# A change to a kernel

A Trainium2 kernel in raw Bass for eight cores. Each change is traced through the code before it is run; then its result is given, and at the end why.

## The inputs

From the reference program:

~~~python
D_MODEL = 1024
BATCH = 8
SEQ = 4096
DEPTH = 1
CONV_CH = D_MODEL // 2
CONV_K = 31
POOL_CH = D_MODEL // 2
POOL_WINDOWS = (2, 4, 8, 16)
N_POOL_GROUPS = len(POOL_WINDOWS)
POOL_GROUP_CH = POOL_CH // N_POOL_GROUPS
POOL_GROUP_OUT = D_MODEL // N_POOL_GROUPS
N_BRANCH = 2
COL_A_VAL = CONV_CH
COL_A_GATE = 2 * CONV_CH
COL_POOL = 2 * CONV_CH + POOL_CH
COL_GATE_A = COL_POOL + D_MODEL
IN_COLS = COL_POOL + N_BRANCH * D_MODEL
D_FF = ((8 * D_MODEL // 3 + 127) // 128) * 128
FFN_K = 3
ALPHA = (2.0 * DEPTH) ** 0.25
BETA = (8.0 * DEPTH) ** -0.25
LN_EPS = 1e-5
N_MOD = 6
def setup_inputs(seed: int = 0) -> dict:
    key = jax.random.key(seed)
    ks = jax.random.split(key, 24)
    f32 = jnp.float32
    L = DEPTH
    def nrm(k, shape, scale):
        return jax.random.normal(k, shape, f32) * scale
    def gain(k, shape):
        return 1.0 + 0.05 * jax.random.normal(k, shape, f32)
    return {
        "x": jax.random.normal(ks[0], (BATCH, SEQ, D_MODEL), f32),
        "c": jax.random.normal(ks[1], (BATCH, D_MODEL), f32),
        "w_ada": nrm(ks[2], (L, D_MODEL, N_MOD * D_MODEL), 0.5 * D_MODEL ** -0.5),
        "b_ada": nrm(ks[3], (L, N_MOD * D_MODEL), 0.02),
        "w_in": nrm(ks[4], (L, D_MODEL, IN_COLS), D_MODEL ** -0.5),
        "w_dw_a": nrm(ks[5], (L, CONV_K, CONV_CH), CONV_K ** -0.5),
        "b_dw_a": nrm(ks[6], (L, CONV_CH), 0.02),
        "ln_a_g": gain(ks[7], (L, CONV_CH)),
        "ln_a_b": nrm(ks[8], (L, CONV_CH), 0.02),
        "w_pw_a": nrm(ks[9], (L, CONV_CH, D_MODEL), BETA * CONV_CH ** -0.5),
        "w_pool": nrm(ks[10], (L, N_POOL_GROUPS, POOL_GROUP_CH, POOL_GROUP_OUT), BETA * POOL_GROUP_CH ** -0.5),
        "pool_scale": gain(ks[11], (L, D_MODEL)),
        "w_out": nrm(ks[12], (L, D_MODEL, D_MODEL), BETA * D_MODEL ** -0.5),
        "ln1_g": gain(ks[13], (L, D_MODEL)),
        "ln1_b": nrm(ks[14], (L, D_MODEL), 0.02),
        "w_up": nrm(ks[15], (L, D_MODEL, 2 * D_FF), BETA * D_MODEL ** -0.5),
        "w_dw_f": nrm(ks[16], (L, FFN_K, 2 * D_FF), FFN_K ** -0.5),
        "b_dw_f": nrm(ks[17], (L, 2 * D_FF), 0.02),
        "w_down": nrm(ks[18], (L, D_FF, D_MODEL), BETA * D_FF ** -0.5),
        "ln2_g": gain(ks[19], (L, D_MODEL)),
        "ln2_b": nrm(ks[20], (L, D_MODEL), 0.02),
    }
~~~

## The kernel

This version passes the check below. Parts that the changes do not touch are left out, as marked.

~~~python
import numpy as np
from contextlib import ExitStack
import concourse.bass as bass
import concourse.mybir as mybir
from concourse.bass_utils import run_bass_kernel_spmd
F32 = mybir.dt.float32
BF16 = mybir.dt.bfloat16
AF = mybir.ActivationFunctionType
ALU = mybir.AluOpType
P = 128
D = 1024
S = 4096
T = 512
NT = S // T
NSUB = T // P
KC = D // P
CONV_K = 31
DFF = 2816
NFF = DFF // P
ALPHA = 2.0 ** 0.25
EPS = 1e-5
NXS = 3
NY = 4
PAD = 31
C_BDWA = 0
C_LNAG = 4
C_LNAB = 8
C_PSC = 12
C_WDWF = 20
C_BDWF = 152
C_C = 196
C_RCNT = 204
C_BADA = 268
C_TAP = 316
NCOLS = 444
NDIR = 8
NCAST = 21
SB_BASE = 16512
SB_END = 229344
PAIRS = ((6, 7), (2, 3), (0, 1), (4, 5))
class Sig:
    def __init__(self, nc, es, name, per):
        self.sem = es.enter_context(nc.semaphore(name))
        self.per = per
    def at(self, it, k):
        return self.sem, it * self.per + k + 1
def build_nc(nt=NT):
    last = nt - 1
    nc = bass.Bass("TRN2", target_bir_lowering=False)
    def din(name, shape, dt=F32):
        return nc.dram_tensor(name, list(shape), dt, kind="ExternalInput").ap()
    def dmid(name, shape, dt):
        return nc.dram_tensor(name, list(shape), dt, kind="Internal").ap()
    x_d = din("x", [S, D])
    cols_d = din("cols", [P, NCOLS])
    ident_d = din("ident", [P, P + 32])
    wada_d = din("wada", [P, 6, KC * D])
    win_d = din("win", [P, 28 * D])
    wout_d = din("wout", [P, KC * D])
    wff_d = din("wff", [66 * P, D])
    wpw_d = din("wpw", [P, 4 * D])
    wpool_d = din("wpool", [P, D])
    lnv_d = din("lnv", [4, D])
    brow_d = din("brow", [1, D])
    out_d = nc.dram_tensor("out", [S, D], F32, kind="ExternalOutput").ap()
    wsc_d = dmid("wsc", [66 * P, D], BF16)
    x1_d = dmid("x1", [S, D], F32)
    h2_d = dmid("h2", [S, D], BF16)
    glu_d = dmid("glu", [4 * P, PAD + S], BF16)
    grow_d = dmid("grow", [1, D], F32)
    es = ExitStack()
    place = [SB_BASE]
    def at(name, off, shape, dt=F32):
        return nc.alloc_sbuf_tensor_at("sb_" + name, list(shape), dt, offset=off)
    def take(nbytes):
        off = place[0]
        place[0] += nbytes
        assert place[0] <= SB_END, place[0]
        return off
    def sb(name, shape, dt=F32):
        n = 4 if dt == F32 else 2
        for d in shape[1:]:
            n *= d
        return at(name, take((n + 31) // 32 * 32), shape, dt)
    cols = sb("cols", [P, NCOLS])
    identb = sb("identb", [P, P], BF16)
    ones_f = sb("ones_f", [P, P])
    modcols = sb("modcols", [P, 6, KC])
    s_bf = sb("s_bf", [P, KC], BF16)
    eps_t, lnt = sb("eps_t", [P, 1]), sb("lnt", [P, 4, NSUB])
    st1, mv1, rs1 = sb("st1", [P, NSUB, 2, 6]), sb("mv1", [P, NSUB, 2]), sb("rs1", [P, NSUB])
    st2, mv2, rs2 = st1, sb("mv2", [P, nt * NSUB, 2]), sb("rs2", [P, nt * NSUB])
    o_st0 = take(192)
    st0, mv0, rs0, nb0 = at("st0", o_st0, [P, NSUB, 2, 6]), sb("mv0", [P, NSUB, 2]), sb("rs0", [P, NSUB]), sb("nb0", [P, NSUB])
    stash = sb("stash", [P, 2 * NFF, 2])
# ... lines 96 to 102 left out
    UP_SLOT = (0, 1, 2, 3, 14, 15, 4, 5) + tuple(range(6, 14)) + (16, 17, 18, 19, 20, 21)
# ... lines 104 to 108 left out
    xr = [at("xr%d" % i, o_xr + 4096 * i, [P, D]) for i in range(NSUB)]
    xb = at("xb", o_xb, [P, NSUB, D], BF16)
    rg = at("rg", o_xb, [P, 4, KC, P], BF16)
    mg = at("mg", o_mg, [P, KC, T], BF16)
    wdn = at("wdn", o_wpool, [P, NFF, D], BF16)
    DN_PARTS = ((0, 1), (1, 5), (5, 13), (13, 14), (14, 17), (17, 22))
    hT = [at("hT0", o_h0, [P, KC, T], BF16), at("hT1", o_h1, [P, KC, T], BF16)]
    o_gs, o_r, o_y = take(4096), take(17280), take(8192)
    glu = at("glu", o_gs, [P, 4, T], BF16)
# ... lines 118 to 137 left out
    identf = at("identf", o_s, [P, P + 32])
    zeros = at("zeros", o_w, [P, 4, PAD], BF16)
    g1b = at("g1b", o_ln1, [P, D])
    s_rep = at("s_rep", o_ln1 + 4096, [P, KC, P], BF16)
    ada_a = at("ada_a", o_wout, [P, KC, KC, P], BF16)
    ada_b = at("ada_b", o_r, [P, KC, KC, P], BF16)
    x2 = [at("x2_%d" % i, o_y + 4096 * i, [P, D]) for i in range(2)]
    ps = es.enter_context(nc.psum_tensor("ps", [P, 8, 512], F32))
    def sig(name, per):
        return Sig(nc, es, name, per)
    q_cols, q_ident, q_ln1, q_ln2 = sig("q_cols", 16), sig("q_ident", 16), sig("q_ln1", 32), sig("q_ln2", 32)
    q_ada = [sig("q_ada%d" % p, 16) for p in range(3)]
    q_rg = sig("q_rg", 16)
    q_win = [sig("q_win%d" % m, 16) for m in range(14)]
    q_wpw, q_wpool = sig("q_wpw", 16), sig("q_wpool", 16)
    q_cast = sig("q_cast", 16)
    q_xr = [sig("q_xr%d" % i, 16) for i in range(NSUB)]
    q_x2 = [sig("q_x2_%d" % i, 16) for i in range(2)]
    q_zero = sig("q_zero", 16)
    q_glu = [sig("q_glu%d" % c, 16) for c in range(4)]
    q_tap = [sig("q_tap%d" % c, 64) for c in range(4)]
    q_x1 = [sig("q_x1_%d" % s, 16) for s in range(NSUB)]
    q_h2 = [sig("q_h2_%d" % i, 16) for i in range(2)]
    q_grow, q_gb, q_brow = sig("q_grow", 16), sig("q_gb", 16), sig("q_brow", 16)
    q_up = [sig("q_up%d" % n, 16) for n in range(NFF)]
    q_dn = [sig("q_dn%d" % i, 16) for i in range(len(DN_PARTS))]
    q_hl = sig("q_hl", 16 * KC)
    q_xs = [sig("q_xs%d" % i, 16) for i in range(NXS)]
    q_out = [sig("q_out%d" % i, 16) for i in range(NXS)]
    t_mod, t_rg = sig("t_mod", 1), sig("t_rg", 1)
    t_tr = sig("t_tr", 4)
    t_a1, t_p, t_conv, t_stat = sig("t_a1", 8), sig("t_p", 4), sig("t_conv", 4), sig("t_stat", 1)
    t_g, t_pw, t_o = sig("t_g", 16), sig("t_pw", 16), sig("t_o", 8)
    t_u, t_d = sig("t_u", 44), sig("t_d", 8)
    a_set = sig("a_set", 2)
    a_sig, a_ub, a_conv, a_ms, a_z = sig("a_sig", 4), sig("a_ub", 4), sig("a_conv", 8), sig("a_ms", 3), sig("a_z", 4)
    a_gate, a_xn, a_xn2 = sig("a_gate", 16), sig("a_xn", 4), sig("a_xn2", 4)
    a_ln1, a_ln2, a_ln0, a_lnf = sig("a_ln1", 2), sig("a_ln2", 2), sig("a_ln0", 4), sig("a_lnf", 8)
    a_ht = sig("a_ht", 8)
    a_mod, a_up, a_stash, a_gelu = sig("a_mod", 8), sig("a_up", 44), sig("a_stash", 44), sig("a_gelu", 22)
    v_wt, v_rep, v_mod, v_row, v_rg, v_fold = sig("v_wt", 4), sig("v_rep", 1), sig("v_mod", 1), sig("v_row", 2), sig("v_rg", 1), sig("v_fold", 8)
    v_glu, v_var, v_z, v_pool, v_gate = sig("v_glu", 4), sig("v_var", 1), sig("v_z", 8), sig("v_pool", 4), sig("v_gate", 16)
    v_sum = sig("v_sum", 6)
    v_res, v_ln1, v_ap, v_ln2, v_ln0 = sig("v_res", 8), sig("v_ln1", 12), sig("v_ap", 8), sig("v_ln2", 12), sig("v_ln0", 12)
    v_nb0, v_nb2 = sig("v_nb0", 2), sig("v_nb2", 1)
    v_u1, v_u2 = sig("v_u1", 44), sig("v_u2", 44)
    v_dm, v_dr, v_lnf, v_apf = sig("v_dm", 8), sig("v_dr", 8), sig("v_lnf", 12), sig("v_apf", 8)
    p_set, p_head, p_win, p_fix = sig("p_set", 3), sig("p_head", 1), sig("p_win", 10), sig("p_fix", 8)
    p_merge, p_carry, p_g, p_next = sig("p_merge", 8), sig("p_carry", 44), sig("p_g", 22), sig("p_next", 4)
    def u_col(base, j, ch):
        return cols[:, base + j * 44 + ch:base + j * 44 + ch + 1]
    def k_front(it):
        return it if it < 2 else 2 * it - 1
    def k_res(it):
        return 2 * it + 4 if it < last else 2 * last + 3
    def slot_here(s, k):
        return q_xr[s].sem, 16 * (k + 1)
    def pair_u(it, n):
        return PAIRS[(26 * it + n) % 4]
    def pair_d(it, s):
        return PAIRS[(26 * it + 22 + s) % 4]
    A, B, C, E = PAIRS
# ... lines 200 to 210 left out
    def pair_o(it, s):
        return (out_pair if it < last else out_pair_last)[s]
    def sync_program(e):
        def load_front(it, s):
            if it == 1:
                e.wait_ge(*a_xn.at(0, s))
            if it >= 3:
                e.wait_ge(*v_ln2.at(it - 3, 3 * s + 2))
                e.wait_ge(q_x1[s].sem, 16 * (it - 2))
            r0 = (it if it < nt else 0) * T + s * P
            e.dma_start(out=xr[s][:, :], in_=(x_d if it < nt else x1_d)[r0:r0 + P, :]).then_inc(q_xr[s].sem, 16)
        def load_third(s):
            if s < 2:
                e.wait_ge(*a_z.at(0, 2 * s + 1))
            else:
                e.wait_ge(*a_xn.at(2, s - 2))
            r0 = 2 * T + s * P
            e.dma_start(out=x2[s % 2][:, :], in_=x_d[r0:r0 + P, :]).then_inc(q_x2[s % 2].sem, 16)
        def load_out_weight(kc):
            s = kc % NSUB
            if kc < NSUB:
                e.wait_ge(*a_xn.at(1, s))
            else:
                e.wait_ge(*v_fold.at(0, s))
            e.dma_start(out=xr[s][:, :], in_=wout_d[:, kc * D:(kc + 1) * D]).then_inc(q_xr[s].sem, 16)
        def load_res(it, s):
            if it == 0:
                e.wait_ge(*v_fold.at(0, 4 + s))
            elif it < last:
                e.wait_ge(*a_xn.at(it + 2, s))
            else:
                e.wait_ge(*v_ln2.at(last - 1, 3 * s + 2))
                e.wait_ge(q_x1[s].sem, 16 * last)
            r0 = it * T + s * P
            e.dma_start(out=xr[s][:, :], in_=x_d[r0:r0 + P, :]).then_inc(q_xr[s].sem, 16)
        def load_taps(it, c):
            if it == 0 and c == 0:
                e.wait_ge(q_zero.sem, 16)
                e.wait_ge(*t_mod.at(1, 0))
            if it > 0:
                e.wait_ge(*t_conv.at(it - 1, c))
            e.wait_ge(q_glu[c].sem, 16 * (it + 1))
            for j in range(4):
                x0 = it * T + PAD - 28 - j
                e.dma_start(out=taps[32 * j:32 * j + 32, 4 * c:4 * c + 4, 0:540],
                            in_=glu_d[c * P:(c + 1) * P, x0:x0 + 540].rearrange("(g p) t -> p g t", g=4)).then_inc(
                    q_tap[c].sem, 16)
        def store_x1(it, s):
            r0 = it * T + s * P
            e.wait_ge(*v_ap.at(it, 2 * s + 1))
            e.dma_start(out=x1_d[r0:r0 + P, :], in_=xr[s][:, :]).then_inc(q_x1[s].sem, 16)
        def load_up(n):
            if n < 16:
                e.wait_ge(*t_g.at(last, 2 * (n - 8) + 1))
            elif n < 18:
                e.wait_ge(*t_pw.at(last, 15))
            else:
                e.wait_ge(*t_o.at(last, 7))
            e.dma_start(out=wup[n][:, :, :, :].rearrange("p w k c -> p w (k c)"),
                        in_=wsc_d[2 * n * P:(2 * n + 2) * P, :].rearrange("(w p) d -> p w d", p=P)).then_inc(
                q_up[n].sem, 16)
        e.dma_start(out=identf[:, :], in_=ident_d).then_inc(q_ident.sem, 16)
        e.dma_start(out=cols[:, :], in_=cols_d).then_inc(q_cols.sem, 16)
        for s in range(NSUB):
            load_front(0, s)
        e.wait_ge(*p_set.at(0, 2))
        e.dma_start(out=glu_d[:, 0:PAD].rearrange("(c p) t -> p c t", p=P), in_=zeros[:, :, :]).then_inc(q_zero.sem, 16)
        for s in range(NSUB):
            load_front(1, s)
        for it in range(nt):
            for c in range(4):
                load_taps(it, c)
            if it == 0:
                e.dma_start(out=g1b[:, :], in_=brow_d.broadcast_to([P, D])).then_inc(q_brow.sem, 16)
                for kc in range(NSUB):
                    load_out_weight(kc)
                for s in range(2):
                    load_third(s)
            if it == 1:
                for s in range(2, 4):
                    load_third(s)
                for kc in range(NSUB, KC):
                    load_out_weight(kc)
            if it > 0:
                for s in range(NSUB):
                    load_res(it - 1, s)
            if it == 1:
                e.wait_ge(*v_fold.at(0, 7))
                for i in range(2):
                    e.dma_start(out=ln1[:, i, :], in_=lnv_d[i:i + 1, :].broadcast_to([P, D])).then_inc(q_ln1.sem, 16)
            if 0 < it < last:
                store_x1(it - 1, 0)
                store_x1(it - 1, 1)
                load_front(it + 2, 0)
                store_x1(it - 1, 2)
                load_front(it + 2, 1)
                store_x1(it - 1, 3)
                load_front(it + 2, 2)
                load_front(it + 2, 3)
        e.wait_ge(q_cast.sem, 16 * NCAST)
        for n in (8, 9, 10, 11):
            load_up(n)
        store_x1(last - 1, 0)
        load_up(12)
        load_up(13)
        store_x1(last - 1, 1)
        load_res(last, 0)
        load_up(14)
        store_x1(last - 1, 2)
        load_res(last, 1)
        load_up(15)
        load_up(16)
        load_up(17)
# ... lines 324 to 326 left out
        def load_norm(it, s):
            if it > 1 and s < 2:
                e.wait_ge(q_out[s].sem, 16 * (2 * (it - 1) if s == 0 else it - 1))
            if s >= 2:
                e.wait_ge(*a_xn2.at(it - 1, s - 2))
            r0 = it * T + s * P
            e.wait_ge(q_x1[s].sem, 16 * (it + 1))
            e.dma_start(out=xs[s % 2][:, :], in_=x1_d[r0:r0 + P, :]).then_inc(q_xs[s % 2].sem, 16)
        def load_xs(it, s):
            if s < 2 and it < last:
                e.wait_ge(*a_xn2.at(it, 2 + s))
            if s < 2 and it == last:
                e.wait_ge(q_out[s].sem, 16 * (2 * it if s == 0 else it))
            if s == 2 and it < last:
                for h in range(2):
# ... lines 342 to 349 left out
        def store_h2(it, s):
            e.wait_ge(*a_xn2.at(it - 1, s))
            r0 = it * T + s * P
            e.dma_start(out=h2_d[r0:r0 + P, :], in_=xn2[:, s % 2, :]).then_inc(q_h2[s % 2].sem, 16)
        def load_h2(it):
            e.wait_ge(*t_u.at(it - 1, 43))
            for h in range(2):
                e.wait_ge(q_h2[h].sem, 32 * it)
            for kc in range(KC):
                e.dma_start(out=hT[0][:, kc, :], in_=h2_d[it * T:(it + 1) * T, kc * P:(kc + 1) * P],
                            transpose=True).then_inc(q_hl.sem, 16)
        def load_down(i):
            a, b = DN_PARTS[i]
            e.dma_start(out=wdn[:, a:b, :], in_=wsc_d[(44 + a) * P:(44 + b) * P, :].rearrange(
                "(c p) d -> p c d", p=P)).then_inc(q_dn[i].sem, 16)
        e.wait_ge(*p_merge.at(last, 7))
        e.dma_start(out=grow_d.rearrange("o (n p) -> p (o n)", p=P), in_=modcols[:, 5, :],
                    allow_slow_non_contiguous=True).then_inc(q_grow.sem, 16)
        load_norm(1, 0)
        load_norm(1, 1)
# ... lines 370 to 384 left out
        for s in range(NSUB):
            e.wait_ge(q_x1[s].sem, 16 * nt)
        e.wait_ge(*v_ln2.at(last, 11))
        load_down(2)
        store_h2(1, 2)
        store_h2(1, 3)
        for it in range(nt):
            if 0 < it < last:
                load_norm(it + 1, 0)
# ... lines 394 to 404 left out
            for s in range(NSUB):
# ... lines 406 to 408 left out
                if s == 0:
                    load_xs(it, 3)
        e.wait_ge(q_out[0].sem, 32 * nt)
        e.wait_ge(q_out[1].sem, 16 * nt)
        e.wait_ge(q_out[2].sem, 16 * nt)
    def tensor_program(e):
        free = {}
        def into(mm, b):
            if b in free:
                mm._wait_ge(*free[b])
        def mod_chunk(stage, b, col):
            for kc in range(KC):
                mm = e.matmul(ps[:, b, col:col + 1], lhsT=stage[:, kc, :], rhs=s_bf[:, kc:kc + 1],
                              start=(kc == 0), stop=(kc == KC - 1))
                if kc == 0:
                    into(mm, b)
            return mm
        def mod_vector(p, stage, b):
            e.wait_ge(q_ada[p].sem, 16)
            for n in range(KC):
                mm = mod_chunk(stage[:, n], b, n)
            mm.then_inc(t_mod.sem, 1)
            free[b] = v_mod.at(p, 0)
        def mod_rows(p, stage, pair):
            e.wait_ge(q_ada[p].sem, 16)
            e.wait_ge(*v_rep.at(0, 0))
            for h in range(2):
                e.wait_ge(*free[pair[h]])
                for kc in range(KC):
                    mm = e.matmul(ps[:, pair[h], :], lhsT=s_rep[:, kc, :], rhs=stage[:, 4 * h:4 * h + 4, kc, :],
                                  start=(kc == 0), stop=(kc == KC - 1))
                free[pair[h]] = v_row.at(0, h)
            mm.then_inc(t_mod.sem, 1)
        def mod_quad(m):
            e.wait_ge(q_rg.sem, 16 * (m + 1))
            for a in range(4):
                mm = mod_chunk(rg[:, a], bank_mod, a)
            mm.then_inc(t_rg.sem, 1)
            free[bank_mod] = v_rg.at(m, 0)
        def transposes(it):
            for q, b in enumerate(banks_tr):
                pb = ps[:, b, :].bitcast(BF16)
                if b in free:
                    e.wait_ge(*free[b])
                for a in range(2):
                    kc = 2 * q + a
                    for s in range(NSUB):
                        mm = e.transpose(pb[:, a * T + s * P:a * T + (s + 1) * P], xb[:, s, kc * P:(kc + 1) * P],
                                         identb[:, :])
                        if kc == 0:
                            mm._wait_ge(*a_xn.at(it, s))
                mm.then_inc(t_tr.sem, 1)
                free[b] = a_ht.at(it, 2 * q + 1)
        def proj(it, k, b, first=False):
            for kc in range(KC):
                if first:
                    e.wait_ge(*a_ht.at(it, kc))
                mm = e.matmul(ps[:, b, :], lhsT=win[:, k, kc, :], rhs=hT[it % 2][:, kc, :], start=(kc == 0),
                              stop=(kc == KC - 1))
                if kc == 0:
                    into(mm, b)
            return mm
        def conv(it, c, b):
            e.wait_ge(*free[b])
            e.wait_ge(q_tap[c].sem, 64 * (it + 1))
            for q in range(8):
                for g in range(4):
                    mm = e.matmul(ps[32 * g:32 * g + 32, b, :], lhsT=wt[:, q * 16 + 4 * c + g, :],
                                  rhs=taps[:, 4 * c + g, 28 - 4 * q:28 - 4 * q + T], start=(q == 0), stop=(q == 7),
                                  tile_position=(0, 32 * g))
            mm.then_inc(t_conv.sem, 1)
            free[b] = a_conv.at(it, 2 * c + 1)
        def stats(it):
            for b in C:
                e.wait_ge(*free[b])
            e.matmul(ps[:, bank_mean, :], lhsT=ones_f[:, :], rhs=nrm[0], start=True, stop=True)._wait_ge(*v_sum.at(it, 4))
            e.matmul(ps[:, bank_sq, :], lhsT=ones_f[:, :], rhs=nrm[2], start=True, stop=True)._wait_ge(
                *v_sum.at(it, 5)).then_inc(t_stat.sem, 1)
            free[bank_mean] = v_z.at(it, 3)
            free[bank_sq] = v_var.at(it, 0)
        def gate(it, j):
            pair = gate_pair[j]
            for w in range(2):
                if it == 0:
                    e.wait_ge(q_win[6 + j].sem, 16)
                proj(it, 12 + 2 * j + w, pair[w]).then_inc(t_g.sem, 1)
                free[pair[w]] = a_gate.at(it, 2 * j + w)
        def branches(it, j):
# ... lines 497 to 509 left out
            e.matmul(ps[:, bd, :], lhsT=wpool[:, g * 256 + (j % 2) * P:g * 256 + (j % 2) * P + P],
                     rhs=pooledT[:, g, :], start=True, stop=True)._wait_ge(
                *v_pool.at(it, g)).then_inc(t_pw.sem, 1)
            free[bd] = v_gate.at(it, 2 * j + 1)
        def mix_out(it, s):
            for h in range(2):
                b = pair_o(it, s)[h]
                for kc in range(KC):
                    if s == 0 and h == 0:
                        e.wait_ge(*p_merge.at(it, kc))
                        if it == 0:
                            e.wait_ge(*v_fold.at(0, kc))
                    mm = e.matmul(ps[:, b, :], lhsT=mg[:, kc, s * P:(s + 1) * P],
                                  rhs=wout[:, kc, h * 512:(h + 1) * 512], start=(kc == 0), stop=(kc == KC - 1))
                    if kc == 0:
                        into(mm, b)
                mm.then_inc(t_o.sem, 1)
                free[b] = v_res.at(it, 2 * s + h)
        e.wait_ge(*a_set.at(0, 1))
        e.wait_ge(*p_set.at(0, 2))
        mod_vector(0, ada_a, A[0])
        mod_vector(1, ada_b, A[1])
        transposes(0)
        for it in range(nt):
            for c in range(4):
                pair = glu_pair[c]
                if it == 0:
                    e.wait_ge(q_win[c].sem, 16)
                proj(it, 2 * c, pair[0], first=(c == 0)).then_inc(t_a1.sem, 1)
                free[pair[0]] = v_glu.at(it, c)
                proj(it, 2 * c + 1, pair[1]).then_inc(t_a1.sem, 1)
                free[pair[1]] = a_sig.at(it, c)
            for g in range(4):
                if it == 0:
                    e.wait_ge(q_win[4 + g // 2].sem, 16)
                proj(it, 8 + g, pool_bank[g]).then_inc(t_p.sem, 1)
                free[pool_bank[g]] = a_ub.at(it, g)
            if it == 1:
                mod_rows(2, ada_a, C)
            gate(it, 0)
            gate(it, 1)
            if it == 0:
                e.wait_ge(*v_wt.at(0, 3))
            for c in range(4):
                conv(it, c, conv_bank[c])
            transposes(it + 1)
            if it > 0:
                mix_out(it - 1, 0)
                mix_out(it - 1, 1)
            stats(it)
            if it > 0:
                mix_out(it - 1, 2)
                mix_out(it - 1, 3)
            gate(it, 2)
            if it == 0:
                e.wait_ge(q_wpw.sem, 16)
                e.wait_ge(q_wpool.sem, 16)
            branches(it, 0)
            branches(it, 1)
            gate(it, 3)
            branches(it, 2)
            gate(it, 4)
            branches(it, 3)
            gate(it, 5)
            branches(it, 4)
            gate(it, 6)
            branches(it, 5)
            gate(it, 7)
            if 1 <= it <= 6:
                mod_quad(it - 1)
            branches(it, 6)
            branches(it, 7)
        for it in range(nt):
            for n in range(NFF):
                if it == 0 and n == 2:
# ... lines 585 to 589 left out
                for w in range(2):
                    b = pair[w]
                    for kc in range(KC):
                        if n == 0 and w == 0:
                            e.wait_ge(*(a_ht.at(nt, kc) if it == 0 else a_mod.at(it - 1, kc)))
                        mm = e.matmul(ps[:, b, :], lhsT=wup[n][:, w, kc, :], rhs=hT[0][:, kc, :],
                                      start=(kc == 0), stop=(kc == KC - 1))
                        if kc == 0:
# ... lines 598 to 620 left out
                for h in range(2):
                    down(s, h, 0, NFF)
    def scalar_program(e):
        def rstd(sg, call, k, lnt, mv, rs, here):
            e.wait_ge(*here)
            e.activation(out=lnt, in_=mv, func=AF.Ln, bias=eps_t[:, 0:1], scale=1.0).then_inc(sg.sem, 1)
            e.activation(out=rs, in_=lnt, func=AF.Exp, scale=-0.5)._wait_ge(*sg.at(call, k)).then_inc(sg.sem, 1)
        def rows_ahead(it, s):
            return x2[s % 2] if it == 2 else xr[s]
        def rstd0(it, h):
            hs = slice(2 * h, 2 * h + 2)
            e.wait_ge(*v_ln0.at(it, 6 * h + 5))
            e.activation(out=lnt[:, 0, hs], in_=mv0[:, hs, 1], func=AF.Ln, bias=eps_t[:, 0:1], scale=1.0).then_inc(
                a_ln0.sem, 1)
            e.activation(out=rs0[:, hs], in_=lnt[:, 0, hs], func=AF.Exp, scale=-0.5)._wait_ge(
                *a_ln0.at(it, 2 * h)).then_inc(a_ln0.sem, 1)
        def rstd2(call, t0, t1):
            ts = slice(t0 * NSUB, t1 * NSUB)
            e.wait_ge(*v_ln2.at(t1 - 1, 11))
            e.activation(out=rs2[:, ts], in_=mv2[:, ts, 1], func=AF.Ln, bias=eps_t[:, 0:1], scale=1.0).then_inc(
                a_ln2.sem, 1)
            e.activation(out=rs2[:, ts], in_=rs2[:, ts], func=AF.Exp, scale=-0.5)._wait_ge(*a_ln2.at(call, 0)).then_inc(
                a_ln2.sem, 1)
        def normalise(it, s):
            if s == 0 and it >= 3:
                e.wait_ge(*t_rg.at(it - 3, 0))
            e.activation(out=xb[:, s, :], in_=rows_ahead(it, s)[:, :], func=AF.Identity, scale=rs0[:, s:s + 1],
                         bias=nb0[:, s:s + 1])._wait_ge(*v_nb0.at(it, s // 2)).then_inc(a_xn.sem, 1)
        def normalise_first(s):
            if s == 0:
                e.wait_ge(*t_rg.at(5, 0))
            e.wait_ge(*slot_here(s, k_front(nt)))
            e.activation(out=xb[:, s, :], in_=xr[s][:, :], func=AF.Identity, scale=rs2[:, s:s + 1],
                         bias=mv2[:, s, 0:1])._wait_ge(*v_nb2.at(0, 0)).then_inc(a_xn.sem, 1)
        def normalise2(it, s):
            r = it * NSUB + s
            k = (4 if s % 2 == 0 else 3) * (it - 1) + s // 2
            e.wait_ge(q_xs[s % 2].sem, 16 * (k + 1))
            if s < 2 and it > 1:
                e.wait_ge(q_out[2].sem, 16 * (it - 1))
            if s >= 2:
                e.wait_ge(q_h2[s % 2].sem, 32 * (it - 1) + 16)
            e.activation(out=xn2[:, s % 2, :], in_=xs[s % 2][:, :], func=AF.Identity, scale=rs2[:, r:r + 1],
                         bias=mv2[:, r, 0:1])._wait_ge(*v_nb2.at(0 if it < last - 1 else 1, 0)).then_inc(a_xn2.sem, 1)
        def modulate(it):
            p = 1 if it < nt else 4
            for kc in range(KC):
                q, a = divmod(kc, 2)
                e.activation(out=hT[it % 2][:, kc, :], in_=ps[:, banks_tr[q], :].bitcast(BF16)[:, a * T:(a + 1) * T],
                             func=AF.Identity, scale=modcols[:, p, kc:kc + 1], bias=modcols[:, p - 1, kc:kc + 1])._wait_ge(
                    *t_tr.at(it, q)).then_inc(a_ht.sem, 1)
        def conv_out(it, c):
            b = conv_bank[c]
            if it == 1 and c == 0:
                e.wait_ge(*a_xn.at(2, 3))
            bias = cols[:, C_BDWA + c:C_BDWA + c + 1]
            e.activation(out=yb[:, c, :], in_=ps[:, b, :], func=AF.Identity, bias=bias, scale=1.0)._wait_ge(
                *t_conv.at(it, c)).then_inc(a_conv.sem, 1)
            if c == 0:
                e.wait_ge(q_glu[0].sem, 16 * (it + 1))
                e.wait_ge(q_glu[1].sem, 16 * (it + 1))
            elif c == 1:
                e.wait_ge(q_glu[2].sem, 16 * (it + 1))
                e.wait_ge(q_glu[3].sem, 16 * (it + 1))
            else:
                e.wait_ge(*v_sum.at(it, 2 * c - 3))
            e.activation(out=nrm[2 if c == 0 else 3], in_=ps[:, b, :], func=AF.Square, bias=bias, scale=1.0).then_inc(
                a_conv.sem, 1)
        def store_glu(it, c):
            e.wait_ge(*v_glu.at(it, c))
            e.dma_start(out=glu_d[c * P:(c + 1) * P, PAD + it * T:PAD + (it + 1) * T], in_=glu[:, c, :]).then_inc(
                q_glu[c].sem, 16)
        def pool_in(it, g):
            if g == 0:
                e.wait_ge(*p_head.at(it, 0))
            e.activation(out=ub[:, g, 15:15 + T], in_=ps[:, pool_bank[g], :], func=AF.Copy)._wait_ge(
                *t_p.at(it, g)).then_inc(a_ub.sem, 1)
        def gates(it, j):
            pair = gate_pair[j]
            if j == 1 and it > 0:
                e.wait_ge(*p_merge.at(it - 1, 7))
            if j == 2:
                e.wait_ge(*v_z.at(it, 7))
            if j >= 3:
                e.wait_ge(*p_merge.at(it, j - 3))
            for w in range(2):
                e.activation(out=sc[:, 2 * (j % 3) + w, :], in_=ps[:, pair[w], :], func=AF.Sigmoid)._wait_ge(
                    *t_g.at(it, 2 * j + w)).then_inc(a_gate.sem, 1)
        e.wait_ge(q_ident.sem, 16)
        e.activation(out=identb[:, :], in_=identf[:, 0:P], func=AF.Copy).then_inc(a_set.sem, 1)
        e.wait_ge(q_cols.sem, 16)
        e.activation(out=s_bf[:, :], in_=cols[:, C_C:C_C + KC], func=AF.Silu).then_inc(a_set.sem, 1)
        e.wait_ge(*p_set.at(0, 2))
        for h in range(2):
# ... lines 715 to 717 left out
        e.wait_ge(*v_mod.at(1, 0))
        modulate(0)
        e.wait_ge(*v_wt.at(0, 3))
        for it in range(nt):
            for c in range(4):
                if it > 0 and c in (0, 2):
                    e.wait_ge(*p_merge.at(it - 1, 5 if c == 0 else 6))
                e.activation(out=sc[:, sig_slot[c], :], in_=ps[:, glu_pair[c][1], :], func=AF.Sigmoid)._wait_ge(
                    *t_a1.at(it, 2 * c + 1)).then_inc(a_sig.sem, 1)
                if c > 0:
                    store_glu(it, c - 1)
            pool_in(it, 0)
            store_glu(it, 3)
            for g in range(1, 4):
                pool_in(it, g)
            if it < last:
                for h in range(2):
                    if it != 1 or h == 1:
                        rstd0(it + 1, h)
            else:
                rstd2(0, 0, last - 1)
            for h in range(2):
                for s in (2 * h, 2 * h + 1):
                    if it == last:
                        normalise_first(s)
                    elif it != 1 or h == 1:
                        normalise(it + 1, s)
                gates(it, h)
            for c in range(4):
                conv_out(it, c)
            modulate(it + 1)
            e.activation(out=nrm[0], in_=ps[:, bank_mean, :], func=AF.Square)._wait_ge(
                *t_stat.at(it, 0)).then_inc(a_ms.sem, 1)
            e.activation(out=nrm[0], in_=nrm[0], func=AF.Ln, bias=eps_t[:, 0:1], scale=1.0)._wait_ge(
                *v_var.at(it, 0)).then_inc(a_ms.sem, 1)
            e.activation(out=nrm[1], in_=nrm[0], func=AF.Exp, scale=-0.5)._wait_ge(
                *a_ms.at(it, 1)).then_inc(a_ms.sem, 1)
            for c in range(4):
                e.activation(out=zT[:, c, :], in_=yb[:, c, :], func=AF.Silu,
                             scale=cols[:, C_LNAG + c:C_LNAG + c + 1], bias=cols[:, C_LNAB + c:C_LNAB + c + 1])._wait_ge(
                    *v_z.at(it, 4 + c)).then_inc(a_z.sem, 1)
            gates(it, 2)
            if it > 0:
                rstd(a_ln1, it - 1, 0, lnt[:, 1, :], mv1[:, :, 1], rs1[:, :], v_ln1.at(it - 1, 11))
            for j in range(3, KC):
                gates(it, j)
                if it == 0 and j == 5:
                    rstd0(2, 0)
                    for s in range(2):
                        normalise(2, s)
        norm_after = ((8, 10, 17, 19), (8, 10, 12, 14))
        def modulate2(it):
            for kc in range(KC):
                i = e.activation(out=hT[0][:, kc, :], in_=hT[0][:, kc, :], func=AF.Identity, scale=modcols[:, 4, kc:kc + 1],
                                 bias=modcols[:, 3, kc:kc + 1])
                if kc == 0:
                    i._wait_ge(q_hl.sem, 16 * KC * it)
                i.then_inc(a_mod.sem, 1)
        def gelu(it, n):
            e.wait_ge(*v_u2.at(it, 2 * n + 1))
            if it > 0:
                e.wait_ge(*p_carry.at(it - 1, 2 * n + 1))
            e.activation(out=yg[n % NY], in_=yg[n % NY],
                         func=AF.Gelu_apprx_tanh).then_inc(a_gelu.sem, 1)
        for it in range(nt):
            for n in range(NFF):
                for w in range(2):
                    ch = w * NFF + n
                    b = pair_u(it, n)[w]
                    if w == 0 and n >= NY:
                        e.wait_ge(*p_g.at(it, n - NY))
                    if w == 0 and n == 0 and 0 < it:
                        e.wait_ge(*p_next.at(it - 1, 3))
                    if it == 0 and w == 0 and n < 2:
                        e.wait_ge(*p_merge.at(last, 7))
                    e.activation(out=(yv, yg)[w][n % NY], in_=ps[:, b, :], func=AF.Identity,
                                 scale=u_col(C_WDWF, 2, ch), bias=cols[:, C_BDWF + ch:C_BDWF + ch + 1])._wait_ge(
                        *t_u.at(it, 2 * n + w)).then_inc(a_up.sem, 1)
                    e.activation(out=stash[:, ch, :], in_=ps[:, b, T - 2:T], func=AF.Copy).then_inc(a_stash.sem, 1)
                if n > 0:
                    gelu(it, n - 1)
                if it == 0 and n == 3:
                    rstd(a_ln1, last, 0, lnt[:, 1, :], mv1[:, :, 1], rs1[:, :], v_ln1.at(last, 11))
                if it == 0 and n == 16:
                    rstd2(1, last - 1, nt)
                if it < last and n in norm_after[it > 0]:
                    normalise2(it + 1, norm_after[it > 0].index(n))
# ... lines 805 to 809 left out
    def vector_program(e):
        def row_stats(sg, call, s, rows, st, mv):
            for a in range(2):
                e.bn_stats(out=st[:, s, a, :], in_=rows[:, a * 512:(a + 1) * 512]).then_inc(sg.sem, 1)
            e.bn_aggr(out=mv, in_=st[:, s, :, :].rearrange("p a b -> p (a b)"))._wait_ge(
                *sg.at(call, 3 * s + 1)).then_inc(sg.sem, 1)
        def front_stats(it, s):
            if it == 2:
                e.wait_ge(q_x2[s % 2].sem, 16 * (s // 2 + 1))
            else:
                e.wait_ge(*slot_here(s, k_front(it)))
            row_stats(v_ln0, it, s, x2[s % 2] if it == 2 else xr[s], st0, mv0[:, s, :])
        def shift0(it, h):
            hs = slice(2 * h, 2 * h + 2)
            e.scalar_tensor_tensor(out=nb0[:, hs], in0=mv0[:, hs, 0], scalar=-1.0, in1=rs0[:, hs], op0=ALU.mult,
                                   op1=ALU.mult)._wait_ge(*a_ln0.at(it, 2 * h + 1)).then_inc(v_nb0.sem, 1)
        def shift2(call, t0, t1):
            ts = slice(t0 * NSUB, t1 * NSUB)
            e.scalar_tensor_tensor(out=mv2[:, ts, 0], in0=mv2[:, ts, 0], scalar=-1.0, in1=rs2[:, ts], op0=ALU.mult,
                                   op1=ALU.mult)._wait_ge(*a_ln2.at(call, 1)).then_inc(v_nb2.sem, 1)
        def apply_rows(sg, call, s, rows, mv, rs, gain, bias):
            e.scalar_tensor_tensor(out=rows[:, :], in0=rows[:, :], scalar=mv[:, s, 0:1], in1=gain,
                                   op0=ALU.subtract, op1=ALU.mult).then_inc(sg.sem, 1)
            e.scalar_tensor_tensor(out=rows[:, :], in0=rows[:, :], scalar=rs[:, s:s + 1], in1=bias,
                                   op0=ALU.mult, op1=ALU.add)._wait_ge(*sg.at(call, 2 * s)).then_inc(sg.sem, 1)
            e.wait_ge(*sg.at(call, 2 * s + 1))
        def mix_res(it, s):
            rows = xr[s]
            e.wait_ge(*slot_here(s, k_res(it)))
            for h in range(2):
                hs = slice(h * 512, (h + 1) * 512)
                e.scalar_tensor_tensor(out=rows[:, hs], in0=rows[:, hs], scalar=ALPHA, in1=ps[:, pair_o(it, s)[h], :],
                                       op0=ALU.mult, op1=ALU.add)._wait_ge(*t_o.at(it, 2 * s + h)).then_inc(v_res.sem, 1)
        def mix_norm(it, s):
            e.wait_ge(*v_res.at(it, 2 * s + 1))
            row_stats(v_ln1, it, s, xr[s], st1, mv1[:, s, :])
        def mix_apply(it, s):
            if s == 0:
                e.wait_ge(*a_ln1.at(it, 1))
                if it == 0:
                    e.wait_ge(q_ln1.sem, 32)
            apply_rows(v_ap, it, s, xr[s], mv1, rs1, ln1[:, 0, :], ln1[:, 1, :])
        def mix_stats(it, s):
            row_stats(v_ln2, it, s, xr[s], st2, mv2[:, it * NSUB + s, :])
        def mod_out(p, b):
            i = e.scalar_tensor_tensor(out=modcols[:, p, :], in0=ps[:, b, 0:KC], scalar=1.0 if p == 1 else 0.0,
                                       in1=cols[:, C_BADA + 8 * p:C_BADA + 8 * p + 8], op0=ALU.add, op1=ALU.add)
            i._wait_ge(*t_mod.at(p, 0)).then_inc(v_mod.sem, 1)
        def mod_quad_out(m):
            p, n = 3 + m // 2, 4 * (m % 2)
            e.scalar_tensor_tensor(out=modcols[:, p, n:n + 4], in0=ps[:, bank_mod, 0:4], scalar=1.0 if p == 4 else 0.0,
                                   in1=cols[:, C_BADA + 8 * p + n:C_BADA + 8 * p + n + 4], op0=ALU.add,
                                   op1=ALU.add)._wait_ge(*t_rg.at(m, 0)).then_inc(v_rg.sem, 1)
        def gate_glu(it, c):
            b = glu_pair[c][0]
            e.wait_ge(*a_sig.at(it, c))
            e.tensor_tensor(out=glu[:, c, :], in0=ps[:, b, :], in1=sc[:, sig_slot[c], :], op=ALU.mult)._wait_ge(
                *t_a1.at(it, 2 * c)).then_inc(v_glu.sem, 1)
        def gate_products(it, j):
            bc, bd = branch_pair[j]
            q = 2 * (j % 3)
            e.wait_ge(*a_gate.at(it, 2 * j + 1))
            e.tensor_tensor(out=sc[:, q, :], in0=ps[:, bc, :], in1=sc[:, q, :], op=ALU.mult)._wait_ge(
                *t_pw.at(it, 2 * j)).then_inc(v_gate.sem, 1)
            e.scalar_tensor_tensor(out=sc[:, q + 1, :], in0=ps[:, bd, :], scalar=cols[:, C_PSC + j:C_PSC + j + 1],
                                   in1=sc[:, q + 1, :], op0=ALU.mult, op1=ALU.mult)._wait_ge(
                *t_pw.at(it, 2 * j + 1)).then_inc(v_gate.sem, 1)
        def fold(kc):
            e.wait_ge(*slot_here(kc % NSUB, 2 + kc // NSUB))
            e.tensor_tensor(out=wout[:, kc, :], in0=xr[kc % NSUB][:, :], in1=g1b[:, :], op=ALU.mult).then_inc(
                v_fold.sem, 1)
        def presum(it, c):
            e.wait_ge(*a_conv.at(it, 2 * c + 1))
            if c == 1:
                e.tensor_tensor(out=nrm[0], in0=yb[:, 0, :], in1=yb[:, 1, :], op=ALU.add).then_inc(v_sum.sem, 1)
                e.tensor_tensor(out=nrm[2], in0=nrm[2], in1=nrm[3], op=ALU.add).then_inc(v_sum.sem, 1)
            else:
                e.tensor_tensor(out=nrm[0], in0=nrm[0], in1=yb[:, c, :], op=ALU.add)._wait_ge(
                    *v_sum.at(it, 2 * c - 4)).then_inc(v_sum.sem, 1)
                e.tensor_tensor(out=nrm[2], in0=nrm[2], in1=nrm[3], op=ALU.add)._wait_ge(
                    *v_sum.at(it, 2 * c - 3)).then_inc(v_sum.sem, 1)
        def pool_out(it, g):
            src = win2[g % 2]
            e.wait_ge(*p_win.at(it, (g + 1) * (g + 2) // 2 - 1))
            e.scalar_tensor_tensor(out=pooledT[:, g, :], in0=src[:, 15:15 + T], scalar=1.0 / (2 << g),
                                   in1=ub[:, g, 15:15 + T], op0=ALU.mult, op1=ALU.subtract).then_inc(v_pool.sem, 1)
# ... lines 896 to 909 left out
        mod_out(1, A[1])
        for it in range(nt):
            ahead = it + 1
            gate_glu(it, 0)
# ... lines 914 to 936 left out
            if it < last:
                for h in range(2):
                    if it != 1 or h == 1:
                        shift0(ahead, h)
            else:
                shift2(0, 0, last - 1)
            pool_out(it, 2)
# ... lines 944 to 960 left out
            for c in range(4):
                e.tensor_tensor(out=yb[:, c, :], in0=yb[:, c, :], in1=ps[:, bank_mean, :], op=ALU.subtract).then_inc(
                    v_z.sem, 1)
            e.wait_ge(*a_ms.at(it, 2))
            for c in range(4):
                e.tensor_tensor(out=yb[:, c, :], in0=yb[:, c, :], in1=nrm[1], op=ALU.mult)._wait_ge(
                    *v_z.at(it, c)).then_inc(v_z.sem, 1)
            if it > 0:
                mix_res(it - 1, 2)
# ... lines 970 to 972 left out
            for j in range(KC):
# ... lines 974 to 982 left out
                if 1 <= it <= 6 and j == 6:
                    mod_quad_out(it - 1)
        for it in range(nt):
            for n in range(NFF):
                for w in range(2):
# ... lines 988 to 1005 left out
                if it == 0 and n == 17:
                    shift2(1, last - 1, nt)
            if it == 0:
                e.wait_ge(q_ln2.sem, 32)
                e.wait_ge(q_gb.sem, 16)
            for s in range(NSUB):
                pair = pair_d(it, s)
                i = s % NXS
                rows = xs[i]
                here = (4 * it + (2 if it < last else 0), 3 * it + (2 if it < last else 0), it, 4 * it + (3 if it < last else 1))[s]
                for h in range(2):
                    b = pair[h]
# ... lines 1018 to 1028 left out
    def gpsimd_program(e):
        cast = [0]
        def cast_ffn(count):
            for k in range(cast[0], min(cast[0] + count, NCAST)):
                i = k + NDIR
                e.dma_start(out=wsc_d[2 * i * P:(2 * i + 2) * P, :], in_=wff_d[2 * i * P:(2 * i + 2) * P, :]).then_inc(
                    q_cast.sem, 16)
            cast[0] += count
        def load_ada(p, stage):
            e.dma_start(out=stage[:, :, :, :].rearrange("p n k c -> p (n k c)"), in_=wada_d[:, p, :]).then_inc(
                q_ada[p].sem, 16)
        def load_quad(m):
            p, n = 3 + m // 2, 4 * (m % 2)
            e.dma_start(out=rg[:, :, :, :].rearrange("p n k c -> p (n k c)"),
                        in_=wada_d[:, p, n * D:(n + 4) * D]).then_inc(q_rg.sem, 16)
        def load_up(n):
            e.dma_start(out=wup[n][:, :, :, :].rearrange("p w k c -> p w (k c)"),
                        in_=wff_d[2 * n * P:(2 * n + 2) * P, :].rearrange("(w p) d -> p w d", p=P)).then_inc(
                q_up[n].sem, 16)
        def load_down(i):
            a, b = DN_PARTS[i]
            e.dma_start(out=wdn[:, a:b, :], in_=wff_d[(44 + a) * P:(44 + b) * P, :].rearrange(
                "(c p) d -> p c d", p=P)).then_inc(q_dn[i].sem, 16)
        def load_in(m):
            e.dma_start(out=win[:, 2 * m:2 * m + 2, :, :].rearrange("p n k c -> p (n k c)"),
                        in_=win_d[:, 2 * m * D:(2 * m + 2) * D]).then_inc(q_win[m].sem, 16)
# ... lines 1055 to 1072 left out
        for it in range(nt):
            k0 = 0
            for g in range(4):
                e.wait_ge(*a_ub.at(it, g))
                for k in range(g + 1):
                    sh, lo = 1 << k, (2 << k) - 1
                    dst = win2[k % 2]
                    a = ub[:, g, :] if k == 0 else win2[(k - 1) % 2]
                    if k > 0:
                        e.wait_ge(*p_win.at(it, k0 - 1))
# ... lines 1083 to 1087 left out
                                    op=ALU.add).then_inc(p_win.sem, 1)
                    k0 += 1
                if it == 0:
                    n = (2 << g) - 1
                    src = win2[g % 2]
                    e.wait_ge(*p_win.at(0, k0 - 1))
                    e.tensor_tensor(out=src[:, 15:15 + n], in0=src[:, 15:15 + n],
                                    in1=cols[:, C_RCNT + g * 16:C_RCNT + g * 16 + n], op=ALU.mult)._wait_ge(
                        *v_pool.at(0, g)).then_inc(p_fix.sem, 1)
                    e.tensor_tensor(out=pooledT[:, g, 0:n], in0=src[:, 15:15 + n], in1=ub[:, g, 15:15 + n],
                                    op=ALU.subtract)._wait_ge(*p_fix.at(0, 2 * g)).then_inc(p_fix.sem, 1)
            if it < last:
                e.wait_ge(*v_pool.at(it, 3))
                if it == 0:
                    e.wait_ge(*p_fix.at(0, 7))
                e.tensor_copy(out=ub[:, :, 0:15], in_=ub[:, :, T:T + 15]).then_inc(p_head.sem, 1)
            if it == last:
                e.wait_ge(*t_a1.at(last, 7))
                for n in range(4):
                    load_up(n)
                e.wait_ge(*t_p.at(last, 3))
                for n in (6, 7):
                    load_up(n)
                e.wait_ge(*t_conv.at(last, 3))
                for n in (4, 5):
                    load_up(n)
                e.wait_ge(*t_tr.at(nt, 3))
                load_down(4)
            if 1 <= it <= 6:
                e.wait_ge(*v_z.at(it, 7))
                load_quad(it - 1)
            for j in range(KC):
                q = 2 * (j % 3)
                if 0 < it < last and j in (1, 3, 5, 7) and (it > 1 or j > 3):
                    cast_ffn(1)
                if it > 0 and j == 0:
                    e.wait_ge(*t_o.at(it - 1, 7))
                e.tensor_tensor(out=mg[:, j, :], in0=sc[:, q, :], in1=sc[:, q + 1, :], op=ALU.add)._wait_ge(
                    *v_gate.at(it, 2 * j + 1)).then_inc(p_merge.sem, 1)
        for it in range(nt):
            def product(n):
                e.wait_ge(*v_u2.at(it, 2 * n))
                if it > 0:
                    e.wait_ge(*p_carry.at(it - 1, 2 * n))
                    if n == 0:
                        e.wait_ge(*t_d.at(it - 1, 7))
                e.tensor_tensor(out=gT[:, n, :], in0=yg[n % NY], in1=yv[n % NY], op=ALU.mult)._wait_ge(
                    *a_gelu.at(it, n)).then_inc(p_g.sem, 1)
            if it > 0:
                e.wait_ge(*p_next.at(it - 1, 3))
            for n in range(NFF):
                if it > 0:
                    for w in range(2):
                        y = (yv, yg)[w][n % NY][:, 0:2]
                        e.tensor_tensor(out=y, in0=y, in1=carry[:, w * NFF + n, :], op=ALU.add)._wait_ge(
                            *v_u2.at(it, 2 * n + w)).then_inc(p_carry.sem, 1)
# ... lines 1144 to 1168 left out
def _colmajor(v, nchunk):
    return np.ascontiguousarray(v.reshape(nchunk, P).T)
def _prep_shared(w_ada, b_ada, w_in, w_dw_a, b_dw_a, ln_a_g, ln_a_b, w_pw_a, w_pool, pool_scale, w_out,
# ... lines 1172 to 1190 left out
    def chunk_cols(wm, n):
        return wm[:, n * P:(n + 1) * P].reshape(KC, P, P).transpose(1, 0, 2).reshape(P, KC * P)
# ... lines 1193 to 1212 left out
    ident = np.concatenate([np.eye(P, dtype=f), np.tile(np.eye(32, dtype=f), (4, 1))], axis=1)
# ... lines 1214 to 1237 left out
~~~

## The check

Each version is built for the chip and then run in the instruction-level simulator with its race detector on. The run must end, and the outputs must be finite and agree with the reference within bounds. A version can fail by a data race, a semaphore race, a deadlock, NaN or inf, wrong values, a read of memory that it has not written, or a refusal by the build. The simulator fills memory that was never written with NaN and refuses most reads of bytes that still belong to an earlier tile.

## Change 1, to the kernel above

~~~diff
--- before.py
+++ after.py
@@ -66,6 +66,7 @@
     wsc_d = dmid("wsc", [66 * P, D], BF16)
     x1_d = dmid("x1", [S, D], F32)
     h2_d = dmid("h2", [S, D], BF16)
+    xn_d = dmid("xn", [T, D], BF16)
     glu_d = dmid("glu", [4 * P, PAD + S], BF16)
     grow_d = dmid("grow", [1, D], F32)
     es = ExitStack()
@@ -161,6 +162,7 @@
     q_grow, q_gb, q_brow = sig("q_grow", 16), sig("q_gb", 16), sig("q_brow", 16)
     q_up = [sig("q_up%d" % n, 16) for n in range(NFF)]
     q_dn = [sig("q_dn%d" % i, 16) for i in range(len(DN_PARTS))]
+    q_xn, q_ht = sig("q_xn", 16), sig("q_ht", 16 * KC)
     q_hl = sig("q_hl", 16 * KC)
     q_xs = [sig("q_xs%d" % i, 16) for i in range(NXS)]
     q_out = [sig("q_out%d" % i, 16) for i in range(NXS)]
@@ -280,6 +282,10 @@
         for it in range(nt):
             for c in range(4):
                 load_taps(it, c)
+            e.wait_ge(*a_xn.at(it + 1, 3))
+            if it > 0:
+                e.wait_ge(q_ht.sem, 16 * KC * it)
+            e.dma_start(out=xn_d.rearrange("(s p) d -> p s d", p=P), in_=xb[:, :, :]).then_inc(q_xn.sem, 16)
             if it == 0:
                 e.dma_start(out=g1b[:, :], in_=brow_d.broadcast_to([P, D])).then_inc(q_brow.sem, 16)
                 for kc in range(NSUB):
@@ -294,6 +300,10 @@
             if it > 0:
                 for s in range(NSUB):
                     load_res(it - 1, s)
+            e.wait_ge(q_xn.sem, 16 * (it + 1))
+            for kc in range(KC):
+                e.dma_start(out=hT[(it + 1) % 2][:, kc, :], in_=xn_d[:, kc * P:(kc + 1) * P], transpose=True).then_inc(
+                    q_ht.sem, 16)
             if it == 1:
                 e.wait_ge(*v_fold.at(0, 7))
                 for i in range(2):
@@ -552,7 +562,6 @@
                 e.wait_ge(*v_wt.at(0, 3))
             for c in range(4):
                 conv(it, c, conv_bank[c])
-            transposes(it + 1)
             if it > 0:
                 mix_out(it - 1, 0)
                 mix_out(it - 1, 1)
@@ -644,6 +653,8 @@
         def normalise(it, s):
             if s == 0 and it >= 3:
                 e.wait_ge(*t_rg.at(it - 3, 0))
+            if it == 2 and s == 0:
+                e.wait_ge(q_xn.sem, 16)
             e.activation(out=xb[:, s, :], in_=rows_ahead(it, s)[:, :], func=AF.Identity, scale=rs0[:, s:s + 1],
                          bias=nb0[:, s:s + 1])._wait_ge(*v_nb0.at(it, s // 2)).then_inc(a_xn.sem, 1)
         def normalise_first(s):
@@ -662,12 +673,19 @@
                 e.wait_ge(q_h2[s % 2].sem, 32 * (it - 1) + 16)
             e.activation(out=xn2[:, s % 2, :], in_=xs[s % 2][:, :], func=AF.Identity, scale=rs2[:, r:r + 1],
                          bias=mv2[:, r, 0:1])._wait_ge(*v_nb2.at(0 if it < last - 1 else 1, 0)).then_inc(a_xn2.sem, 1)
+        def modulate_rows(it):
+            p = 1 if it < nt else 4
+            for kc in range(KC):
+                i = e.activation(out=hT[it % 2][:, kc, :], in_=hT[it % 2][:, kc, :], func=AF.Identity,
+                                 scale=modcols[:, p, kc:kc + 1], bias=modcols[:, p - 1, kc:kc + 1])
+                if kc == 0:
+                    i._wait_ge(q_ht.sem, 16 * KC * it)
+                i.then_inc(a_ht.sem, 1)
         def modulate(it):
-            p = 1 if it < nt else 4
             for kc in range(KC):
                 q, a = divmod(kc, 2)
                 e.activation(out=hT[it % 2][:, kc, :], in_=ps[:, banks_tr[q], :].bitcast(BF16)[:, a * T:(a + 1) * T],
-                             func=AF.Identity, scale=modcols[:, p, kc:kc + 1], bias=modcols[:, p - 1, kc:kc + 1])._wait_ge(
+                             func=AF.Identity, scale=modcols[:, 1, kc:kc + 1], bias=modcols[:, 0, kc:kc + 1])._wait_ge(
                     *t_tr.at(it, q)).then_inc(a_ht.sem, 1)
         def conv_out(it, c):
             b = conv_bank[c]
@@ -745,7 +763,6 @@
                 gates(it, h)
             for c in range(4):
                 conv_out(it, c)
-            modulate(it + 1)
             e.activation(out=nrm[0], in_=ps[:, bank_mean, :], func=AF.Square)._wait_ge(
                 *t_stat.at(it, 0)).then_inc(a_ms.sem, 1)
             e.activation(out=nrm[0], in_=nrm[0], func=AF.Ln, bias=eps_t[:, 0:1], scale=1.0)._wait_ge(
@@ -761,6 +778,8 @@
                 rstd(a_ln1, it - 1, 0, lnt[:, 1, :], mv1[:, :, 1], rs1[:, :], v_ln1.at(it - 1, 11))
             for j in range(3, KC):
                 gates(it, j)
+                if j == 4:
+                    modulate_rows(it + 1)
                 if it == 0 and j == 5:
                     rstd0(2, 0)
                     for s in range(2):
@@ -1111,10 +1130,10 @@
                 e.wait_ge(*t_conv.at(last, 3))
                 for n in (4, 5):
                     load_up(n)
-                e.wait_ge(*t_tr.at(nt, 3))
+                e.wait_ge(q_xn.sem, 16 * nt)
                 load_down(4)
             if 1 <= it <= 6:
-                e.wait_ge(*v_z.at(it, 7))
+                e.wait_ge(q_xn.sem, 16 * (it + 1))
                 load_quad(it - 1)
             for j in range(KC):
                 q = 2 * (j % 3)
~~~

### Trace

1. The diff, in order.
 - New DRAM buffer `xn_d` [512, 1024] BF16.
 - New semaphores `q_xn` (16 per trip) and `q_ht` (16*8 = 128 per trip).
 - Sync, after `load_taps`: a wait on `a_xn.at(it + 1, 3)`, a wait on `q_ht` when it > 0, and a store of `xb` to `xn_d`.
 - Sync, after `load_res`: a wait on `q_xn`, then eight transposing DMAs into `hT[(it + 1) % 2]`.
 - Tensor: `transposes(it + 1)` leaves the loop; `transposes(0)` stays.
 - Scalar: `normalise(2, 0)` gains a `q_xn` wait; `modulate_rows` is added; `modulate` has p fixed to 1; the loop call of `modulate` goes; `modulate_rows(it + 1)` runs after `gates(it, 4)`.
 - Gpsimd: `load_down(4)` and `load_quad` wait on `q_xn` instead of `t_tr` and `v_z`.

2. Operands and shapes of the new path. `xb` is [128, 4, 1024] and `xn_d.rearrange("(s p) d -> p s d", p=P)` has the same shape, with partitions in dim 0 on the SBUF side. Each transpose reads [512, 128] BF16 and writes [128, 512] in SBUF from the sync queue. The Trainium skill's DMA page requires a 2-byte dtype, an SBUF destination and HWDGE for this form; all three hold. Only sync issues transposes in the printed lines, so the warning about two transposing streams does not bite here. Legality is settled for what is printed.

3. Is `xn_d` overwritten while transposes still read it? The store of trip it waits for `q_ht` at 128*it, which is every transpose of trip it-1. At it = 1 that is 128, and at it = 7 it is 896. The transposes wait for `q_xn` at 16*(it+1), the full increment of that trip's store. Both directions are ordered.

4. Do the transposes overwrite `hT` before its readers finish? At trip it they write `hT[(it + 1) % 2]`, whose last readers are the projections of trip it-1, ending with gate 7. Sync has passed `a_xn.at(it + 1, 3)`. For that increment, scalar has already run `gates(it - 1, 7)`, which waits for `t_g.at(it - 1, 15)`. At it = 3 that is t_g 48, the end of trip 2. The readers are finished. For it = 0, whatever else shares `o_h1` is set in lines left out, so no claim is made there.

5. `xb` reuse. `normalise(2, 0)` in trip 0 would overwrite rows the first store reads; the added `e.wait_ge(q_xn.sem, 16)` covers it. `rg` lies over `xb`; `load_quad(it - 1)` waits for `q_xn` 16*(it+1), so trip 1 waits for 32, the second store. `normalise(3, 0)` waits for `t_rg.at(0, 0)`, which follows that load. `load_down(4)` waits for 128, the eighth store. These places hold.

6. Counts after the removals. `t_tr` is now incremented 4 times, by `transposes(0)`, and `modulate(0)` waits for at most 4. `a_ht` still receives 8 per call: 8 from `modulate(0)`, then 8 per `modulate_rows`. Projections at trip it wait for `a_ht` 8*it + kc + 1, and for it > 0 `modulate_rows(it)` comes in the previous trip. The printed waits on `t_tr` all have a producer.

7. Trip 0 of the sync queue, run by hand. The taps wait for `q_glu` 16, which scalar's stores provide. The wait `a_xn.at(1, 3)` is a_xn >= 8: `normalise(0, ·)` gives 4 and `normalise(1, 0..3)` gives 8. Its inputs are `load_front(1, s)`, issued before the loop. The `xn_d` store goes out. `load_out_weight(0..3)` waits for a_xn 5 to 8, already met. `load_third(0)` and `load_third(1)` wait for `a_z` 2 and 4, which scalar reaches before `gates(0, 2)`, needing nothing later from sync. Then `q_xn` 16 and the transposes take `q_ht` to 128. Scalar's `modulate_rows(1)` waits for 128 after `gates(0, 4)`, and at j = 5 `normalise(2, 0)` and `normalise(2, 1)` raise a_xn to 10. Trip 0 can end.

8. Trip 1 of the sync queue. After `load_taps(1, c)` comes `e.wait_ge(*a_xn.at(it + 1, 3))`, which is `a_xn.at(2, 3)`, value 2*4 + 3 + 1 = 12. The count stands at 10 from step 7. The missing two come from `normalise(2, 2)` and `normalise(2, 3)`, run by scalar in its trip 1 at h = 1. What do these need, and has sync already issued it?

9. Following that need.
 - `normalise(2, 2)` reads `rows_ahead(2, 2)`, which is `x2[0]`, and waits for `v_nb0.at(2, 1)` = 6.
 - That increment is `shift0(2, 1)`, which waits for `a_ln0.at(2, 3)`.
 - That is `rstd0(2, 1)`, whose first line is `e.wait_ge(*v_ln0.at(it, 6 * h + 5))`, so v_ln0 = 2*12 + 11 + 1 = 36.
 - Those counts come from `row_stats` in `front_stats(2, 2)` and `front_stats(2, 3)`, each behind `e.wait_ge(q_x2[s % 2].sem, 16 * (s // 2 + 1))`, which is 32 for s = 2 and 3.
 - `q_x2` is incremented only in `load_third`. Trip 0 issued s = 0 and 1, so each semaphore holds 16.

10. Where are the other two loads issued? They sit in the same sync trip: `if it == 1:` / `for s in range(2, 4):` / `load_third(s)`. In the edited text this block comes after the inserted wait for 12. The sync queue takes its waits in program order, so it stays at a_xn >= 12 with the count at 10, and the loads that would let the count rise are behind it.

11. Is there another route to 12? Every a_xn increment is in `normalise` or `normalise_first`, all on scalar. Scalar in trip 1 meets `rstd0(2, 1)` before any other of these. Gpsimd, tensor and vector issue no load of `x2` rows 2 and 3 in the printed lines, and the left-out vector call sites cannot raise `q_x2` beyond what `load_third` gives. `load_third(2)` itself asks only for `a_xn.at(2, 0)` = 9, already met, so only its position behind the new wait stops it. The cycle sync → scalar → vector → sync is closed on every schedule.

12. Remaining places. For it >= 2 the same wait uses `load_front` rows issued in an earlier trip, so trip 1 is the special one. The stop comes before the last trip's `normalise_first`. Lines left out in `kernel`, `branches` and `gpsimd_program` do not bear on the cycle.

13. Weighing. The DRAM round trip, the `hT` reuse and the `xb` waits are ordered in the printed code. The inserted wait for a_xn 12 stands in front of the loads of third-tile rows 2 and 3, on which that count depends. This is certain on every schedule and is met in trip 1. The forecast is a deadlock.

Verdict before the run: it deadlocks (chance of passing: 3 in 100).

### Result

The version deadlocked.

~~~text
DeadlockException: Deadlock detected!
simulate(): machine quiescent with 40 timeline(s) still parked — deadlock:
  core 0 I-11481: parked on SemWait { wait: SyncWait { sync_type: semaphore, id: 129, ant_name: Some("q_x2_0"), wait_mode: sem_ge_imm, wait_value: Some(32), wait_reg: None }, receive_overhead_ns: 11 }
  core 0 I-13651: parked on SemWait { wait: SyncWait { sync_type: semaphore, id: 225, ant_name: Some("v_pool"), wait_mode: sem_ge_imm, wait_value: Some(5), wait_reg: None }, receive_overhead_ns: 8 }
  core 0 I-14889: parked on SemWait { wait: SyncWait { sync_type: semaphore, id: 205, ant_name: Some("a_xn"), wait_mode: sem_ge_imm, wait_value: Some(12), wait_reg: None }, receive_overhead_ns: 0 }
  core 0 I-885: parked on SemWait { wait: SyncWait { sync_type: semaphore, id: 219, ant_name: Some("v_row"), wait_mode: sem_ge_imm, wait_value: Some(1), wait_reg: None }, receive_overhead_ns: 29 }
~~~

## Trying a fix

Steps 8 to 10 found this fault: `a_xn` at 12 is the inserted sync wait, `q_x2_0` at 32 the vector wait in `front_stats(2, 2)`. The store must follow `load_third(2)` and `load_third(3)`; placing it after `load_out_weight` too keeps the original order of all those loads.

~~~diff
--- before.py
+++ after.py
@@ -283,8 +283,4 @@
             for c in range(4):
                 load_taps(it, c)
-            e.wait_ge(*a_xn.at(it + 1, 3))
-            if it > 0:
-                e.wait_ge(q_ht.sem, 16 * KC * it)
-            e.dma_start(out=xn_d.rearrange("(s p) d -> p s d", p=P), in_=xb[:, :, :]).then_inc(q_xn.sem, 16)
             if it == 0:
                 e.dma_start(out=g1b[:, :], in_=brow_d.broadcast_to([P, D])).then_inc(q_brow.sem, 16)
@@ -298,4 +294,8 @@
                 for kc in range(NSUB, KC):
                     load_out_weight(kc)
+            e.wait_ge(*a_xn.at(it + 1, 3))
+            if it > 0:
+                e.wait_ge(q_ht.sem, 16 * KC * it)
+            e.dma_start(out=xn_d.rearrange("(s p) d -> p s d", p=P), in_=xb[:, :, :]).then_inc(q_xn.sem, 16)
             if it > 0:
                 for s in range(NSUB):
~~~

In trip 1 both `x2` loads need only `a_xn` 9 and 10, so `q_x2` reaches 32 and `a_xn` reaches 12. In trip 0 the store now follows `a_z` 4, which scalar reaches before `modulate_rows(1)`. No count or space changes. The left-out places of `fold` and whatever shares `o_h1` are the remaining risk, along with a race that the deadlock hid; a pass is likely. Chance of passing: 82 in 100.

The patched version passed the check.

The pass confirms that the patched version completes in the simulator; it was not run on a chip. The patch cures the fault and keeps the whole change, but adds more order than the cycle needs: the store also follows `load_out_weight`, and in trip 0 the `a_z` waits too. It gives up starting the store before those loads. That `front_stats(2, 2)` runs in trip 1 rests on left-out call sites.

## Why change 1 failed

The rule, from the code, is that a queue runs its waits in program order, so a load behind a wait cannot feed the count that the wait asks for. In the passing kernel nothing on the sync queue waited for the whole of tile 2 ahead of `load_third(2)` and `load_third(3)`. A chip would hang too (not run): the Trainium skill's page "Debugging Trainium Hangs" lists unsatisfiable semaphore waits as a cause.

The trace in hindsight. The forecast was right, and steps 8 to 10 decided it. Recounted, 36 for v_ln0, 6 for v_nb0 and 896 for q_ht agree with the code. In step 9 the quoted `e.wait_ge` is the first instruction of `rstd0`, not its first line, which sets `hs`. Step 7's "`normalise(0, ·)` gives 4" and the `front_stats` call sites in step 9 rest on left-out lines; the parked waits agree with both. The doubt in step 4 about what shares `o_h1` is not settled by the deadlock. The pass of the patched version clears it for the simulator only; there, as in change 1, the transposes of trip 0 follow `a_z` 4. Step 12 names a `kernel` function; the function that encloses `branches` and `gpsimd_program` is `build_nc`.

To carry over. When a wait is put into a queue, list what the queue issues behind it, in that trip and in later ones, and check that the awaited count needs none of it, directly or through another engine, with special care for a trip whose loads are placed differently, as trip 1 is here.
